# A change to a kernel

A Trainium2 kernel in raw Bass. Each change is traced through the code before it is run; then its result is given, and at the end why.

## The inputs

From the reference program:

~~~python
D_MODEL = 1024
BATCH = 1
SEQ = 256
DEPTH = 1
CHUNK = 64
N_META = 16
Q_BLOCK = 128
ROPE_THETA = 10000.0
NORM_EPS = 1e-6
NEG_INF = -1e30
FOX_HEADS = 8
FOX_HEAD_DIM = 64
DSA_HEADS = 8
Q_RANK = 256
KV_RANK = 128
QK_NOPE_DIM = 64
QK_ROPE_DIM = 32
V_HEAD_DIM = 64
IDX_HEADS = 4
IDX_HEAD_DIM = 64
IDX_ROPE_DIM = 32
IDX_TOPK_MAX = 256
N_EXPERTS = 32
TOP_K = 4
D_EXPERT = D_MODEL
SWIGLU_ALPHA = 1.702
SWIGLU_LIMIT = 7.0
EXPERT_BLOCK = 128
FOX_WIDTH = FOX_HEADS * FOX_HEAD_DIM
DSA_WIDTH = DSA_HEADS * V_HEAD_DIM
IN_SPLITS = (FOX_WIDTH, FOX_WIDTH, FOX_WIDTH, FOX_HEADS, Q_RANK, KV_RANK, QK_ROPE_DIM, IDX_HEAD_DIM, IDX_HEADS, D_MODEL, D_MODEL)
D_IN = sum(IN_SPLITS)
kernel_name = 'hybrid_fox_dsa_moe_meta_layer'
_drawn_inputs = setup_inputs
def setup_inputs(seed: int = 0) -> dict:
    key = jax.random.key(seed)
    ks = jax.random.split(key, 24)
    f32 = jnp.float32
    L = DEPTH
    def nrm(k, shape, scale):
        return jax.random.normal(k, shape, f32) * scale
    def gain(k, shape):
        return 1.0 + 0.02 * jax.random.normal(k, shape, f32)
    return {
        'x': nrm(ks[0], (BATCH, SEQ, D_MODEL), 1.0),
        'meta_tokens': nrm(ks[1], (N_META, D_MODEL), 1.0),
        'norm_mix_g': gain(ks[2], (L, D_MODEL)),
        'w_in': nrm(ks[3], (L, D_MODEL, D_IN), D_MODEL ** -0.5),
        'b_forget': nrm(ks[4], (L, FOX_HEADS), 0.1),
        'q_norm_g': gain(ks[5], (L, Q_RANK)),
        'w_uq': nrm(ks[6], (L, Q_RANK, DSA_HEADS * (QK_NOPE_DIM + QK_ROPE_DIM)), Q_RANK ** -0.5),
        'kv_norm_g': gain(ks[7], (L, KV_RANK)),
        'w_uk': nrm(ks[8], (L, DSA_HEADS, QK_NOPE_DIM, KV_RANK), KV_RANK ** -0.5),
        'w_uv': nrm(ks[9], (L, DSA_HEADS, KV_RANK, V_HEAD_DIM), KV_RANK ** -0.5),
        'w_qidx': nrm(ks[10], (L, Q_RANK, IDX_HEADS * IDX_HEAD_DIM), Q_RANK ** -0.5),
        'kidx_ln_g': gain(ks[11], (L, IDX_HEAD_DIM)),
        'kidx_ln_b': nrm(ks[12], (L, IDX_HEAD_DIM), 0.02),
        'w_branch_a': nrm(ks[13], (L, FOX_WIDTH, D_MODEL), FOX_WIDTH ** -0.5),
        'w_branch_b': nrm(ks[14], (L, DSA_WIDTH, D_MODEL), DSA_WIDTH ** -0.5),
        'w_out': nrm(ks[15], (L, D_MODEL, D_MODEL), D_MODEL ** -0.5),
        'norm_ffn_g': gain(ks[16], (L, D_MODEL)),
        'w_router': nrm(ks[17], (L, D_MODEL, N_EXPERTS), D_MODEL ** -0.5),
        'b_router': nrm(ks[18], (L, N_EXPERTS), 0.01),
        'w_gate_up': nrm(ks[19], (L, N_EXPERTS, D_MODEL, 2 * D_EXPERT), D_MODEL ** -0.5),
        'b_gate_up': nrm(ks[20], (L, N_EXPERTS, 2 * D_EXPERT), 0.01),
        'w_down': nrm(ks[21], (L, N_EXPERTS, D_EXPERT, D_MODEL), D_EXPERT ** -0.5),
        'b_down': nrm(ks[22], (L, N_EXPERTS, D_MODEL), 0.01),
        'norm_final_g': gain(ks[23], (D_MODEL,)),
    }
def setup_inputs(seed=0):
    import zlib
    import numpy as np
    out = dict(_drawn_inputs(seed))
    spreads = {}
    factors = {'kv_norm_g': 3.241, 'b_gate_up': 8.0, 'b_down': 8.0, 'norm_final_g': 2.904}
    for name, (base, spread) in spreads.items():
        noise = np.random.default_rng([zlib.crc32(name.encode()), seed]).standard_normal(out[name].shape)
        drawn = base * np.exp(spread * noise) if base else spread * noise
        out[name] = jnp.asarray(drawn.astype(out[name].dtype))
    for name, factor in factors.items():
        out[name] = (out[name] * factor).astype(out[name].dtype)
    return out
~~~

## The kernel

This version passes the check below. Parts that the changes do not touch are left out, as marked.

~~~python
import concourse.bass as bass
from concourse import mybir
from contextlib import ExitStack
P = 128
D = 1024
SEQ = 256
META = 16
KEYS = META + SEQ
CH = D // P
HEADS = 8
HD = 64
NOPE, ROPE = 64, 32
QK = NOPE + ROPE
QRANK, KVRANK = 256, 128
IH, ID = 4, 64
TOPK_SEL = 64
EXPERTS, TOPK = 32, 4
ARENA = 32352
CAP = 64
PAIRS = EXPERTS // 2
RCOLS = EXPERTS + 2
EPS = 1e-6
# ... lines 23 to 26 left out
MID = 8 + QRANK + KVRANK + ROPE + ID + IH
# ... lines 28 to 31 left out
TILES = [(P, META), (P, META + P), (META, 0)]
WIDTH = [META + P, META + 2 * P]
K_ID, K_LT, K_ONE, K_FM, K_CM, K_IOTA, K_COS, K_SIN = 0, 128, 256, 384, 656, 928, 992, 1040
K_THR = 1088
KCOLS = 1092
# ... lines 37 to 39 left out
GU_ROWS = 4
DN_ROWS = 2 * GU_ROWS
EWIDTH = GU_ROWS * 2 * D
ESLOT = 2 * NSLOT * SLOT // EWIDTH
GU_LOADS = CH // GU_ROWS
EXPERT_LOADS = GU_LOADS + 1
# ... lines 46 to 48 left out
QWIDTH = EWIDTH // QUARTERS
UNROLL = 2
TURN_LOADS = 2 * UNROLL * EXPERT_LOADS
TURN_USES = TURN_LOADS // ESLOT
# ... lines 53 to 59 stand in the diff
KEPT_EXPERT = 2 * UNROLL * KEPT_TURN + 1
# ... lines 61 to 65 left out
BIAS_TURN = KEPT_TURN + 1
# ... lines 67 to 69 left out
V_MIX, V_FFN, V_Q, V_KV, V_ROWS = 0, 8, 16, 18, 19
# ... lines 71 to 105 left out
def build(nc, x, meta, w_in, b_forget, w_uq, w_uk, w_uv, w_qidx, kln_g, kln_b, w_a, w_b, w_out,
# ... lines 107 to 114 left out
    with ctx:
        def sb(name, cols, dt=f32):
            return ctx.enter_context(nc.sbuf_tensor(name, [P, cols], dt))
        def sem(name):
            return ctx.enter_context(nc.semaphore(name))
        ring = sb("ring", NSLOT * SLOT)
        kst = sb("kst", KCOLS)
        h1 = sb("h1", 2 * D)
        vT = sb("vT", V_ROWS)
# ... lines 124 to 127 left out
        st = sb("st", 64)
# ... lines 129 to 136 left out
        def take(n):
            at[0] += n
            assert at[0] <= ARENA, at[0]
            return arena[:, at[0] - n:at[0]]
# ... lines 141 to 197 left out
        prm = [late[:, 512 + n * P:512 + (n + 1) * P] for n in range(2)]
# ... lines 199 to 205 stand in the diff
        braw = [hT[32 * n:32 * n + EXPERTS, D:2 * D] for n in (1, 2)]
# ... lines 207 to 212 left out
        xg = squares.rearrange("p (c j) -> p c j", c=CH)
        pick = take(2 * P).rearrange("p (t j) -> p t j", t=2)
        pickg = take(4 * CAP).rearrange("p (e t j) -> p e t j", e=2, t=2)
# ... lines 216 to 224 left out
        bdn = arena[0:EXPERTS, kept_at[at_merged]:kept_at[at_merged] + D]
# ... lines 226 to 232 stand in the diff
        gfin = more[:, 3 * D:4 * D]
        ident = kst[:, K_ID:K_ID + P]
# ... lines 235 to 238 left out
        iota = kst[:, K_IOTA:K_IOTA + CAP]
        thr = kst[:, K_THR:K_THR + SEQ // CAP]
        cos = kst[:, K_COS:K_COS + 48].rearrange("p (t n) -> p t n", t=3)
        sin = kst[:, K_SIN:K_SIN + 48].rearrange("p (t n) -> p t n", t=3)
        psum = ctx.enter_context(nc.psum_tensor("psum", [P, 8 * 512], f32))
# ... lines 244 to 249 stand in the diff
        s_vec2 = sem("latent_vectors_loaded")
        s_idn = sem("identity_loaded")
        s_kst = sem("constants_loaded")
        s_bias = sem("biases_loaded")
        s_mixw = sem("small_mixer_weights_loaded")
        s_btf = sem("biases_transposed")
        s_bT = sem("biases_in_sbuf")
# ... lines 257 to 300 left out
        s_hss = sem("h_squares_summed")
# ... lines 302 to 308 stand in the diff
        s_rank = sem("ranks_counted")
# ... lines 310 to 313 left out
        s_np = sem("pass_count_ready")
# ... lines 315 to 322 stand in the diff
        s_pick = sem("pick_ready")
        s_pkg = sem("gated_picks_ready")
        s_gath = sem("pair_gathered")
        s_xg0 = sem("first_quarter_of_first_gather_in_sbuf")
        s_xg = sem("gathered_in_sbuf")
        s_pgf = sem("gated_pick_transposed")
        s_pgt = sem("gated_pick_in_sbuf")
        s_glu = sem("glu_clamped")
        s_lin = sem("features_of_odd_expert_out_of_psum")
        s_low = sem("features_of_even_expert_out_of_psum")
# ... lines 333 to 347 stand in the diff
        s_ach = sem("scalar_step")
# ... lines 349 to 367 left out
        def cols(first, n):
            return slice(first, first + n) if isinstance(first, int) else bass.ds(first, n)
        def strided(row, c, j):
            return row.rearrange("q (b p j) -> q b j p", p=P, j=j)[:, c // j, c % j, :]
        def slot(n):
            return ring[:, (n % NSLOT) * SLOT:(n % NSLOT + 1) * SLOT]
        def eslot(k):
            home, n = divmod(k % ESLOT, ESLOT // 2)
            return (ring if home else more)[:, n * EWIDTH:(n + 1) * EWIDTH]
# ... lines 377 to 390 left out
        def _(sp):
# ... lines 392 to 548 left out
                    whole_pass(b)
# ... lines 550 to 557 stand in the diff
# ... lines 558 to 563 left out
            for dst, src in ((bfor, b_forget), (klng, kln_g), (klnb, kln_b), (brt, b_router)):
                pool.dma_start(dst[:], src.broadcast_to([P, dst.shape[1]])).then_inc(s_late, 16)
            pool.dma_start(kst[:, P:KCOLS], consts[:, P:KCOLS]).then_inc(s_kst, 16)
# ... lines 567 to 583 left out
        def _(sc):
# ... lines 585 to 679 left out
            for i, (b, t, h) in enumerate(ITEMS):
# ... lines 681 to 687 left out
                if i % 2 == 1:
                    name = ("gate", i // 2)
                    dst = (gaS if i < 16 else gbS)[:, i // 2 % CH, :]
# ... lines 691 to 695 left out
# ... lines 696 to 710 stand in the diff
                              bias=st[:, 24 + t:25 + t]).then_inc(s_rex, 1)
            sc.wait_ge(s_np, 1)
            n_pass = sc.value_load(npi[0:1, 0:1], min_val=1, max_val=SEQ // CAP)
            def rows_out(tb, o, home, read=None):
                slot_done(sc, tb, o)
                if read is not None:
                    sc.wait_ge(s_act, read)
                sc.activation(gl.rearrange("q (b j p) -> q b j p", p=P, j=DN_ROWS),
                              banks(home, home + 2).rearrange("q (b p j) -> q b j p", p=P, j=DN_ROWS),
                              ACT.Copy).then_inc(s_gl, 1)
# ... lines 721 to 755 stand in the diff
                              ACT.Copy).then_inc(s_bT, 1)
                sigmoid(b * EXPERTS)
# ... lines 758 to 762 left out
                sc.activation(gT, bank[1][0:EXPERTS, 0:2 * P], ACT.Copy).then_inc(s_gT, 1)
# ... lines 764 to 767 left out
                tb = sc.snap(b * TURNS + (TURNS - 1))
                expert_pair(tb, 0, False)
# ... lines 770 to 787 stand in the diff
# ... lines 788 to 792 left out
            def scaled(dst, src, vec, cols):
                return v.tensor_tensor(dst, src, vec.unsqueeze(2).broadcast_to([P] + cols), ALU.mult)
# ... lines 795 to 824 left out
            def scaled_features(t):
                rows, col = TILES[t]
                wait_emptied(dve, ("xT", t, 1))
                dve.wait_ge(s_rb, t + 1)
# ... lines 829 to 834 stand in the diff
                          job_bank("vec")[:, V_FFN:V_Q].rearrange("p (j b) -> p b j", j=GU_ROWS))
            empty_end(v.tensor_copy(vT[:, 0:V_FFN], job_bank("vec")[:, 0:V_FFN]), "vec")
# ... lines 837 to 976 left out
            for m in range(4):
# ... lines 978 to 986 left out
# ... lines 987 to 1009 stand in the diff
            msk = rk[:, 192:256]
            def add_projected(t, n):
                name = ("out", t, n)
                wait_filled(dve, name)
                dst = h1[:, t * D + 512 * n:t * D + 512 * (n + 1)]
                empty_end(v.tensor_tensor(dst, dst, job_bank(name), ALU.add), name)
            def features_out(t, n):
                name = ("hT", t, n)
                wait_filled(dve, name)
                src = job_bank(name).rearrange("p (c k) -> p c k", c=4)
# ... lines 1020 to 1027 stand in the diff
                dve.wait_ge(s_hri, t + 1)
            def choose(t):
# ... lines 1030 to 1039 left out
                v.tensor_scalar(st[:, 24 + t:25 + t], m8[:, 0:1], -1.0, None, ALU.mult).then_inc(s_rmx, 1)
            def rank_tile(t):
                dve.wait_ge(s_rank, t + 1)
# ... lines 1043 to 1049 stand in the diff
            add_projected(1, 0)
# ... lines 1051 to 1062 left out
            link(v.tensor_reduce(st[:, 49:50], st[:, 52:56], AX.X, ALU.add))
            v.tensor_copy(npi[:], st[:, 49:50]).then_inc(s_np, 1)
            dve.wait_ge(s_np, 1)
            n_pass = dve.value_load(npi[0:1, 0:1], min_val=1, max_val=SEQ // CAP)
            bias = biasT[:].rearrange("p (m e) -> p m e", e=EXPERTS)
            STEPS, FIRST_STEPS = 3, 1 + 4 + 4
            TURN_STEPS = 2 * UNROLL * STEPS
            PASS_STEPS = FIRST_STEPS + (EXPERTS - 1) * STEPS + 1
            def gate_weights(mlink, b):
                dve.wait_ge(s_rex, 2)
# ... lines 1073 to 1075 left out
                mlink(v.tensor_tensor(gt3, ex.rearrange("p (t e) -> p t e", t=2),
# ... lines 1077 to 1082 stand in the diff
                    step[0] += 1
# ... lines 1084 to 1098 stand in the diff
                    return v.tensor_tensor(dst.rearrange("p (m j) -> p m j", m=8), src,
                                           bias[:, m:m + 8, cols(e, 1)].broadcast_to([P, 8, CAP]), ALU.add)
                dve.wait_ge(s_tf, x + 1)
                mlink(with_bias(glu, rows[:, :, 0:CAP], 0))
                if read is None:
                    mlink(with_bias(lin, rows[:, :, CAP:2 * CAP], 8))
                else:
                    with_bias(lin, rows[:, :, CAP:2 * CAP], 8).then_inc(read, 1)
                v.tensor_scalar(glu, glu, 7.0, None, ALU.min).then_inc(s_glu, 1)
                if read is not None:
                    dve.wait_ge(read, count)
                mlink(v.tensor_scalar(lin, lin, 7.0, -7.0, ALU.min, ALU.max))
            def activated(mlink, x, glu=glu):
# ... lines 1112 to 1176 stand in the diff
                    mlink = expert_steps(dve.snap(b * PASS_STEPS + j * TURN_STEPS + FIRST_STEPS))
                    for u in range(UNROLL):
                        expert_pair(mlink, tb, u, j, False)
                j = TURNS - 1
# ... lines 1181 to 1197 stand in the diff
            tr = nc.tensor.transpose
            def loaded(n):
                pe.wait_ge(slot_loaded[n % NSLOT], 16 * (n // NSLOT + 1))
            def used(last, n):
                last.then_inc(wide_used[n % ESLOT], 1)
# ... lines 1203 to 1511 left out
            def route(t, n):
                wait_emptied(pe, ("hT", t, n))
                wrv = wr[:].rearrange("p (c e) -> p c e", c=CH)
                for c in range(4 * n, 4 * n + 4):
                    ins = mm(bank[7 - t][:, 0:EXPERTS], hT[:, c, t * P:(t + 1) * P], wrv[:, c, :],
# ... lines 1517 to 1531 stand in the diff
            for t in range(2):
# ... lines 1533 to 1562 left out
            residual_features(1, 1)
# ... lines 1564 to 1570 stand in the diff
            mm(rb[:, 96:128], ltri, mk[1], start=False, stop=False)
            mm(rb[:, 128:160], ones, mk[1], start=False, stop=True).then_inc(s_rank, 1)
# ... lines 1573 to 1588 stand in the diff
                idx = GU_LOADS + o
# ... lines 1590 to 1593 left out
# ... lines 1594 to 1608 stand in the diff
                        arrived(tb, o + k)
                        if o + k == GU_LOADS - 1 and e == 1:
                            pe.wait_ge(s_ahead, ahead[1])
                    if c == CH - 1:
                        before_end()
                    idx = GU_LOADS + o + k
                    w = eslot(idx)[:, 2 * j * D:2 * (j + 1) * D]
                    is_kept = kept is not None and k == 1 and j >= KEPT_FROM[kept]
                    if is_kept and kept == 0 and j == KEPT_FROM[0]:
                        pe.wait_ge(s_kept, kept_loads[0])
                    for n in range(2):
                        for h in range(2):
                            part = w[:, h * D + n * 512:h * D + (n + 1) * 512]
                            if is_kept:
                                piece = kept_at[KEPT_BASE[kept] + (j - KEPT_FROM[kept]) * 4 + 2 * h + n]
# ... lines 1624 to 1644 stand in the diff
                else:
                    arrived(tb, o)
                idx = GU_LOADS + o
# ... lines 1648 to 1692 stand in the diff
# ... lines 1693 to 1695 left out
                elif left == 0 and q == QUARTERS - 1:
                    pe.wait_ge(s_seventh, ahead[0])
                elif q < QUARTERS - 1:
                    pe.wait_ge(quarter_loaded[left, q], ahead[0])
                else:
                    pe.wait_ge(wide_loaded[idx % ESLOT], b * (16 * PASS_USES) + 16 * PASS_USES)
            def end_down(idx, b, c0, c1, home, rows):
                for c in range(c0, c1):
                    end_part(idx, c, CH, b)
                    ins = down_chunk(c, eslot(idx)[:, c * D:(c + 1) * D], c == 0, c == CH - 1, home, rows)
                    if c % 2 == 1:
                        used(ins, idx)
            def last_pair(tb, b):
                u = UNROLL - 1
# ... lines 1710 to 1761 stand in the diff
                    expert_pair(tb, u, False, u)
                for t in range(2):
# ... lines 1764 to 1777 stand in the diff
                        expert_pair(tb, u)
# ... lines 1779 to 1787 stand in the diff
# ... lines 1788 to 1797 left out
    half = ROPE // 2
    inv = (np.float32(10000.0) ** (-np.arange(half, dtype=np.float32) / np.float32(half))).astype(np.float32)
    for t, (rows, col) in enumerate(TILES):
# ... lines 1801 to 1826 left out
~~~

## The check

Each version is built for the chip and then run in the instruction-level simulator with its race detector on. The run must end, and the outputs must be finite and agree with the reference within bounds. A version can fail by a data race, a semaphore race, a deadlock, NaN or inf, wrong values, a read of memory that it has not written, or a refusal by the build. The simulator fills memory that was never written with NaN and refuses most reads of bytes that still belong to an earlier tile.

## Change 1, to the kernel above

~~~diff
--- before.py
+++ after.py
@@ -53,7 +53,7 @@
 TURNS = PAIRS // UNROLL
 KEPT_TURN = 5
 PIECE = 512
-KEPT_FROM = (1, 2)
+KEPT_FROM = (1, 1)
 KEPT_PIECES = [(GU_ROWS - j) * 2 * D // PIECE for j in KEPT_FROM]
 KEPT_BASE = (KEPT_PIECES[1], 0)
 KEPT_LOADS = 5
@@ -199,7 +199,6 @@
         pM = [late[0:META, 1024 * n:1024 * n + 2 * SEQ].rearrange("p (u k) -> p u k", u=2) for n in range(2)]
         logf = logf.rearrange("p (a n) -> p a n", a=4)
         at[0] = 0
-        hs = take(2 * D).rearrange("p (t n) -> p t n", t=2)
         hT = take(2 * D)
         gl, glu, lin = hT[:, 0:D], hT[:, D:D + 512], hT[:, D + 512:2 * D]
         sg = gl[:, 0:512]
@@ -226,7 +225,10 @@
         pickgT = wr[:]
         glu_end, pickgT_end = squares[:, 0:512], squares[:, 512:512 + 2 * P]
         gT = kst[0:EXPERTS, K_LT:K_LT + 2 * P]
+        ident_once = kst[:, K_ONE:K_ONE + P]
         yr = kst[:, K_FM:K_FM + 512]
+        unused = yr
+        zeros, eps = st[:, 40:42], st[:, 62:63]
         OUT_COLS = (slice(0, 256), slice(256, D))
         fin = more[:, 0:2 * D].rearrange("p (t n) -> p t n", t=2)
         spare = more[:, 2 * D:3 * D]
@@ -244,6 +246,9 @@
         bank = [psum[:, n * 512:(n + 1) * 512] for n in range(8)]
         def banks(a, b):
             return psum[:, a * 512:b * 512]
+        ODD, EVEN, SUMS = 0, 2, 4
+        def total(t):
+            return banks(SUMS + 2 * t, SUMS + 2 * t + 2)
         s_x = [sem(f"x_tile{t}_loaded") for t in range(3)]
         s_first = sem("first_half_of_first_weights_loaded")
         s_vec = sem("feature_vectors_loaded")
@@ -302,7 +307,6 @@
         s_hms = sem("h_mean_square_ready")
         s_hsd = sem("h_deviation_ready")
         s_hri = sem("h_scale_ready")
-        s_hs = sem("h_scaled")
         s_three = sem("third_quarter_of_projection_done")
         s_half = sem("first_half_of_projection_done")
         s_rt = sem("router_products_ready")
@@ -315,8 +319,6 @@
         s_bdn = sem("down_biases_loaded")
         s_gzf = sem("gates_transposed")
         s_gT = sem("gates_by_expert_in_sbuf")
-        s_bm = sem("gated_down_biases_ready")
-        s_ba = [sem(f"down_biases_of_tile{t}_added") for t in range(2)]
         s_gl = sem("gate_up_rows_in_sbuf")
         s_tf = sem("gate_up_transposed")
         s_pick0 = sem("first_pick_ready")
@@ -333,15 +335,13 @@
         s_sig = sem("sigmoid_ready")
         s_act = sem("activation_ready")
         s_y = sem("down_rows_in_sbuf")
-        s_sc = sem("rows_scattered")
-        s_acc = [sem(f"rows_of_tile{t}_added") for t in range(2)]
+        s_sum = [sem(f"rows_of_tile{t}_complete_in_psum") for t in range(2)]
+        s_begun = sem("pass_begun")
         s_fss = sem("final_squares_summed")
-        s_fms = sem("final_mean_square_ready")
         s_fsd = sem("final_deviation_ready")
         s_fri = sem("final_scale_ready")
-        s_bank = sem("first_bank_of_tile_holds_last_rows")
-        s_fg = sem("rows_of_tile1_times_gain")
-        s_fin = sem("output_rows_of_tile0_ready")
+        s_fg = sem("rows_of_tile0_times_gain")
+        s_fin0 = sem("output_rows_of_tile0_ready")
         s_fin1 = sem("output_rows_of_tile1_ready")
         s_out = sem("output_stored")
         s_dch = sem("vector_step")
@@ -550,8 +550,8 @@
             sp.wait_ge(wide_used[0], n_pass * (QUARTERS * PASS_USES))
             sp.dma_start(gfin, norm_final_g.rearrange("(a n) -> a n", a=1).broadcast_to([P, D])).then_inc(s_gfin, 16)
             for n, col in enumerate(OUT_COLS):
-                sp.wait_ge(s_fin, n + 1)
-                sp.dma_start(out[0, 0:P, col], fin[:, 0, col]).then_inc(s_out, 16)
+                sp.wait_ge(s_fin1, n + 1)
+                sp.dma_start(out[0, P:2 * P, col], fin[:, 1, col]).then_inc(s_out, 16)
             sp.wait_ge(s_out, 64)
         @block.gpsimd
         def _(pool):
@@ -696,15 +696,14 @@
             sc.activation(st[:, 60:61], st[:, 61:62], ACT.Sqrt)
             for t in range(2):
                 for n in range(2):
+                    k = 2 * t + n
                     wait_emptied(sc, ("out", t, n))
-                sc.activation(hs[:, t, :], h1[:, t * D:(t + 1) * D], ACT.Square,
-                              accum_out=st[:, 20 + t:21 + t]).then_inc(s_hss, 1)
+                    sc.activation(unused, h1[:, 512 * k:512 * (k + 1)], ACT.Square,
+                                  accum_out=st[:, 36 + k:37 + k]).then_inc(s_hss, 1)
+                    sc.wait_ge(s_hss, k + 1)
                 sc.wait_ge(s_hms, t + 1)
-                sc.activation(st[:, 22 + t:23 + t], st[:, 22 + t:23 + t], ACT.Sqrt).then_inc(s_hsd, 1)
-                sc.wait_ge(s_hri, t + 1)
-                sc.activation(hs[:, t, :].rearrange("q (b j p) -> q b j p", p=P, j=GU_ROWS),
-                              h1[:, t * D:(t + 1) * D].rearrange("q (b p j) -> q b j p", p=P, j=GU_ROWS),
-                              ACT.Copy, scale=st[:, 22 + t:23 + t]).then_inc(s_hs, 1)
+                sc.activation(st[:, 22 + t:23 + t], st[:, 22 + t:23 + t], ACT.Sqrt, scale=1.0 / D,
+                              bias=eps).then_inc(s_hsd, 1)
             for t in range(2):
                 sc.wait_ge(s_rmx, t + 1)
                 sc.activation(rk[:, 64 + 32 * t:96 + 32 * t], rk[:, 32 * t:32 * t + 32], ACT.Exp,
@@ -721,35 +720,39 @@
             def sigmoid(x, src=glu):
                 sc.wait_ge(s_glu, x + 1)
                 sc.activation(sg, src, ACT.Sigmoid, scale=1.702).then_inc(s_sig, 1)
-            def pick_out(x, home, dst=pickgT):
-                sc.wait_ge(s_pgf, x + 1)
-                sc.activation(dst[0:CAP, :], bank[home][0:CAP, 0:2 * P], ACT.Copy)
-                sc.activation(dst[CAP:2 * CAP, :], bank[home][0:CAP, 0:2 * P], ACT.Copy).then_inc(s_pgt, 1)
+            def pick_out(home, col=0, dst=pickgT):
+                src = bank[home][0:CAP, col:col + 2 * P]
+                sc.activation(dst[0:CAP, :], src, ACT.Copy)
+                sc.activation(dst[CAP:2 * CAP, :], src, ACT.Copy).then_inc(s_pgt, 1)
             def down_out(tb, o, home):
                 slot_done(sc, tb, o)
                 sc.activation(yr, bank[home], ACT.Copy).then_inc(s_y, 1)
             def expert_pair(tb, u, last):
                 a = tb * (2 * UNROLL) + 2 * u
                 o = 2 * EXPERT_LOADS * u
-                rows_out(tb, o + 1, 2, a + 1)
-                pick_out(a, 7)
+                rows_out(tb, o + 1, ODD, a + 1)
                 if last:
-                    pick_out(a + 1, 6, pickgT_end)
+                    sc.wait_ge(s_pgf, a + 2)
+                    pick_out(EVEN + 1)
+                    pick_out(EVEN + 1, 2 * P, pickgT_end)
                     sigmoid(a + 1, glu_end)
-                    down_out(tb, o + 2, 1)
-                    down_out(tb, o + 3, 0)
+                    down_out(tb, o + 2, EVEN)
+                    down_out(tb, o + 3, ODD)
                     return
-                down_out(tb, o + 2, 1)
+                sc.wait_ge(s_pgf, a + 1)
+                pick_out(EVEN + 1)
+                down_out(tb, o + 2, EVEN)
                 sigmoid(a + 1)
-                rows_out(tb, o + 4, 2, a + 2)
-                pick_out(a + 1, 7)
-                down_out(tb, o + 5, 1)
+                rows_out(tb, o + 4, EVEN, a + 2)
+                sc.wait_ge(s_pgf, a + 2)
+                pick_out(ODD + 1)
+                down_out(tb, o + 5, ODD)
                 sigmoid(a + 2)
             with sc.Fori(0, n_pass) as b:
-                sc.wait_ge(s_low, b * PAIRS + 1)
+                sc.wait_ge(s_begun, b + 1)
                 for n in range(2):
                     sc.dma_start(braw[n], b_gu[0, :, n * D:(n + 1) * D]).then_inc(s_bias, 16)
-                rows_out(sc.snap(b * TURNS), -1, 6)
+                rows_out(sc.snap(b * TURNS), -1, EVEN)
                 sc.wait_ge(s_btf, b + 1)
                 sc.activation(biasT[:].rearrange("p (h n) -> p h n", h=2),
                               banks(0, 2).rearrange("p (h n) -> p h n", h=2)[:, :, 0:CH * EXPERTS],
@@ -770,18 +773,16 @@
                 expert_pair(tb, 1, True)
             sc.activation(st[:, 60:61], st[:, 61:62], ACT.Sqrt)
             for t in range(2):
-                sc.wait_ge(s_acc[t], n_pass * EXPERTS)
-                sc.activation(spare, h1[:, t * D:(t + 1) * D], ACT.Square,
-                              accum_out=st[:, 28 + t:29 + t]).then_inc(s_fss, 1)
+                sc.wait_ge(s_sum[t], n_pass)
+                sc.activation(spare, total(t), ACT.Square, accum_out=st[:, 28 + t:29 + t]).then_inc(s_fss, 1)
                 sc.wait_ge(s_fss, t + 1)
-            sc.wait_ge(s_fms, 1)
-            sc.activation(st[:, 30:32], st[:, 30:32], ACT.Sqrt).then_inc(s_fsd, 1)
+            sc.activation(st[:, 30:32], st[:, 28:30], ACT.Sqrt, scale=1.0 / D, bias=eps).then_inc(s_fsd, 1)
             sc.wait_ge(s_fri, 1)
             sc.wait_ge(s_fg, 1)
             for n, col in enumerate(OUT_COLS):
-                sc.activation(fin[:, 1, col], fin[:, 1, col], ACT.Copy, scale=st[:, 31:32]).then_inc(s_fin1, 1)
-                sc.wait_ge(s_fin1, n + 1)
-                sc.dma_start(out[0, P:2 * P, col], fin[:, 1, col]).then_inc(s_out, 16)
+                sc.activation(fin[:, 0, col], fin[:, 0, col], ACT.Copy, scale=st[:, 30:31]).then_inc(s_fin0, 1)
+                sc.wait_ge(s_fin0, n + 1)
+                sc.dma_start(out[0, 0:P, col], fin[:, 0, col]).then_inc(s_out, 16)
         @block.vector
         def _(dve):
             v = nc.vector
@@ -829,6 +830,8 @@
                 v.tensor_tensor(xnT[:, :, col:col + rows], xr[:, :, t * P:(t + 1) * P],
                                 bank[7 - t][:, 0:P].unsqueeze(1).broadcast_to([P, CH, P]), ALU.mult).then_inc(s_xn, 1)
             dve.wait_ge(s_clear, 1)
+            v.memset(zeros, 0.0)
+            v.memset(eps, EPS)
             input_scale(0)
             wait_filled(dve, "vec")
             v.tensor_copy(vT[:, V_FFN:V_Q].rearrange("p (b j) -> p b j", j=GU_ROWS),
@@ -987,23 +990,23 @@
                 v.tensor_tensor(a, a, b_, ALU.add).then_inc(s_mg, 1)
             rk3 = rank[:].rearrange("p (t e) -> p t e", t=2)
             gt3 = gates[:].rearrange("p (t e) -> p t e", t=2)
-            def pick_tile(t, col):
-                return v.tensor_tensor(pick[:, t, :].rearrange("p (e j) -> p e j", e=2),
-                                       iota.unsqueeze(1).broadcast_to([P, 2, CAP]),
-                                       rk3[:, t, col].unsqueeze(2).broadcast_to([P, 2, CAP]), ALU.is_equal)
-            def pick_pair(col):
-                pick_tile(0, col)
-                return pick_tile(1, col)
+            def pick_tile(t, first):
+                for e in range(2):
+                    ins = v.tensor_scalar(pick[:, t, e * CAP:(e + 1) * CAP], iota, rk3[:, t, cols(first + e, 1)],
+                                          st[:, 22 + t:23 + t], ALU.is_equal, ALU.mult)
+                return ins
+            def pick_pair(first):
+                pick_tile(0, first)
+                return pick_tile(1, first)
             def gathered_first(n):
                 dve.wait_ge(s_gath, n * 2 + 1)
                 for k in range(2):
                     scaled(xg[:, 2 * k:2 * k + 2, :], bank[0][:, 256 * k:256 * (k + 1)].rearrange("p (c j) -> p c j", c=2),
                            vT[:, V_FFN + 2 * k:V_FFN + 2 * k + 2], [2, P]).then_inc(s_xg if k else s_xg0, 1)
-            def gathered(n, first=0):
-                for k in range(first, 2):
-                    dve.wait_ge(s_gath, n * 2 + (k + 1))
-                    scaled(xg[:, 4 * k:4 * k + 4, :], bank[k].rearrange("p (c j) -> p c j", c=4),
-                           vT[:, V_FFN + 4 * k:V_FFN + 4 * k + 4], [4, P]).then_inc(s_xg, 1)
+            def gathered(n, k, home):
+                dve.wait_ge(s_gath, n * 2 + (k + 1))
+                scaled(xg[:, 4 * k:4 * k + 4, :], bank[home].rearrange("p (c j) -> p c j", c=4),
+                       vT[:, V_FFN + 4 * k:V_FFN + 4 * k + 4], [4, P]).then_inc(s_xg, 1)
             lg = rk[:, 0:64].rearrange("p (t e) -> p t e", t=2)
             ex = rk[:, 64:128]
             wk = rk[:, 128:192]
@@ -1020,8 +1023,8 @@
                 empty_end(scaled(hT[:, 4 * n:4 * n + 4, t * P:(t + 1) * P], src,
                                  vT[:, V_FFN + 4 * n:V_FFN + 4 * n + 4], [4, P]), name)
             def row_scale(t):
-                dve.wait_ge(s_hss, t + 1)
-                v.tensor_scalar(st[:, 22 + t:23 + t], st[:, 20 + t:21 + t], 1.0 / D, EPS, ALU.mult,
+                dve.wait_ge(s_hss, 2 * t + 2)
+                v.tensor_tensor(st[:, 22 + t:23 + t], st[:, 36 + 2 * t:37 + 2 * t], st[:, 37 + 2 * t:38 + 2 * t],
                                 ALU.add).then_inc(s_hms, 1)
                 dve.wait_ge(s_hsd, t + 1)
                 v.reciprocal(st[:, 22 + t:23 + t], st[:, 22 + t:23 + t]).then_inc(s_hri, 1)
@@ -1043,7 +1046,7 @@
                 v.scalar_tensor_tensor(rk3[:, t, 0:EXPERTS], bank[7][:, 64 + 32 * t:96 + 32 * t], RANK0,
                                        msk[:, 32 * t:32 * t + 32], ALU.add, ALU.mult).then_inc(s_rkt, 1)
                 dve.wait_ge(s_rkt, t + 1)
-                pick_tile(t, slice(0, 2)).then_inc(s_pick0, 1)
+                pick_tile(t, 0).then_inc(s_pick0, 1)
             add_projected(0, 0)
             add_projected(0, 1)
             features_out(0, 0)
@@ -1077,6 +1080,7 @@
                                       st[:, 26:28].unsqueeze(2).broadcast_to([P, 2, EXPERTS]), ALU.mult))
                 dve.wait_ge(s_bT, b + 1)
                 v.tensor_scalar(gz, gt3, st[:, 50:51], None, ALU.mult)
+                v.tensor_scalar(ident_once, ident, st[:, 50:51], None, ALU.mult)
             def expert_steps(first):
                 step = [0]
                 def mlink(ins):
@@ -1084,15 +1088,13 @@
                     ins.then_inc(s_moe, 1)
                     dve.wait_ge(s_moe, first + step[0])
                 return mlink
-            def picks(mlink, g, pair):
+            def picks(g, pair):
                 for e in range(2):
                     for t in range(2):
-                        ins = v.tensor_tensor(pickg[:, e, t, :], pick[:, t, e * CAP:(e + 1) * CAP],
-                                              gt3[:, t, cols(pair + e, 1)].broadcast_to([P, CAP]), ALU.mult)
+                        ins = v.tensor_scalar(pickg[:, e, t, :], iota, rk3[:, t, cols(pair + e, 1)],
+                                              gt3[:, t, cols(pair + e, 1)], ALU.is_equal, ALU.mult)
                 ins.then_inc(s_pkg, 1)
-                dve.wait_ge(s_pkg, g + 1)
-                pick_pair(cols(pair + 2, 2)).then_inc(s_pick, 1)
-                dve.wait_ge(s_pick, g + 1)
+                pick_pair(pair + 2).then_inc(s_pick, 1)
             def clamped(mlink, x, e, home, read=None, count=None, glu=glu):
                 rows = banks(home, home + 2).rearrange("p (m j) -> p m j", m=8)
                 def with_bias(dst, src, m):
@@ -1112,65 +1114,37 @@
                 dve.wait_ge(s_sig, x + 1)
                 mlink(v.scalar_tensor_tensor(lin, lin, 1.0, glu, ALU.add, ALU.mult))
                 v.tensor_tensor(glu, lin, sg, ALU.mult).then_inc(s_act, 1)
-            def add_rows(x):
-                for t in range(2):
-                    dve.wait_ge(s_sc, x * 2 + (t + 1))
-                    half = h1[:, t * D:(t + 1) * D]
-                    v.tensor_tensor(half, half, banks(4 + 2 * t, 6 + 2 * t), ALU.add).then_inc(s_acc[t], 1)
-                for t in range(2):
-                    dve.wait_ge(s_acc[t], x + 1)
-            def add_last_rows(x, b):
-                for t in range(2):
-                    for n in range(2):
-                        if n == 0:
-                            dve.wait_ge(s_bank, b * 2 + (t + 1))
-                        else:
-                            dve.wait_ge(s_sc, x * 2 + (t + 1))
-                        part = h1[:, t * D + n * 512:t * D + (n + 1) * 512]
-                        ins = v.tensor_tensor(part, part, bank[4 + 2 * t + n], ALU.add)
-                    ins.then_inc(s_acc[t], 1)
-                for t in range(2):
-                    dve.wait_ge(s_acc[t], x + 1)
-            def expert_pair(mlink, tb, u, j, last, b=None):
+            def expert_pair(mlink, tb, u, j, last):
                 g = tb * UNROLL + u
                 x = tb * (2 * UNROLL) + 2 * u
                 pair = j * (2 * UNROLL) + 2 * u
-                picks(mlink, g, pair)
+                picks(g, pair)
                 if last:
-                    clamped(mlink, x + 1, pair + 1, 4, s_lin, g + 1, glu_end)
+                    clamped(mlink, x + 1, pair + 1, ODD, s_lin, g + 1, glu_end)
                     activated(mlink, x + 1, glu_end)
                     mlink(v.tensor_scalar(rank[:], rank[:], -float(CAP), None, ALU.add))
-                    add_rows(x)
-                    add_last_rows(x + 1, b)
                     return
-                gathered(g + 1)
-                add_rows(x)
-                clamped(mlink, x + 1, pair + 1, 4, s_lin, g + 1)
+                gathered(g + 1, 0, EVEN)
+                gathered(g + 1, 1, ODD)
+                clamped(mlink, x + 1, pair + 1, ODD, s_lin, g + 1)
                 activated(mlink, x + 1)
-                clamped(mlink, x + 2, pair + 2, 2, s_low, g + 2)
-                add_rows(x + 1)
+                clamped(mlink, x + 2, pair + 2, EVEN, s_low, g + 2)
                 activated(mlink, x + 2)
             with dve.Fori(0, n_pass) as b:
                 gathered_first(b * PAIRS)
-                gathered(b * PAIRS, 1)
+                gathered(b * PAIRS, 1, 1)
                 mlink = expert_steps(dve.snap(b * PASS_STEPS))
-                v.memset(st[:, 51:52], 0.0).then_inc(s_low, 1)
+                v.memset(st[:, 51:52], 0.0).then_inc(s_begun, 1)
                 mlink(v.tensor_scalar(rk3[:, :, EXPERTS:RCOLS], rk3[:, :, 0:2], -float(CAP), None, ALU.add))
                 gate_weights(mlink, b)
                 x = b * EXPERTS
-                clamped(mlink, x, 0, 4)
+                clamped(mlink, x, 0, EVEN, s_low, b * PAIRS + 1)
                 activated(mlink, x)
                 with dve.Fori(0, BIAS_TURN) as j:
                     tb = dve.snap(b * TURNS + j)
                     mlink = expert_steps(dve.snap(b * PASS_STEPS + j * TURN_STEPS + FIRST_STEPS))
                     for u in range(UNROLL):
                         expert_pair(mlink, tb, u, j, False)
-                for t in range(2):
-                    dve.wait_ge(s_bm, b * 2 + (t + 1))
-                    half = h1[:, t * D:(t + 1) * D]
-                    v.tensor_tensor(half, half, banks(4 + 2 * t, 6 + 2 * t), ALU.add).then_inc(s_ba[t], 1)
-                for t in range(2):
-                    dve.wait_ge(s_ba[t], b + 1)
                 v.memset(st[:, 50:51], 0.0)
                 with dve.Fori(BIAS_TURN, TURNS - 1) as j:
                     tb = dve.snap(b * TURNS + j)
@@ -1181,17 +1155,16 @@
                 tb = dve.snap(b * TURNS + j)
                 mlink = expert_steps(dve.snap(b * PASS_STEPS + j * TURN_STEPS + FIRST_STEPS))
                 expert_pair(mlink, tb, 0, j, False)
-                expert_pair(mlink, tb, 1, j, True, b)
+                expert_pair(mlink, tb, 1, j, True)
             dve.wait_ge(s_gfin, 16)
-            v.tensor_tensor(fin[:, 1, :], h1[:, D:2 * D], gfin, ALU.mult).then_inc(s_fg, 1)
-            dve.wait_ge(s_fss, 2)
-            v.tensor_scalar(st[:, 30:32], st[:, 28:30], 1.0 / D, EPS, ALU.mult, ALU.add).then_inc(s_fms, 1)
+            dve.wait_ge(s_fss, 1)
+            v.tensor_tensor(fin[:, 0, :], total(0), gfin, ALU.mult).then_inc(s_fg, 1)
             dve.wait_ge(s_fsd, 1)
             v.reciprocal(st[:, 30:32], st[:, 30:32]).then_inc(s_fri, 1)
             dve.wait_ge(s_fri, 1)
             for col in OUT_COLS:
-                v.scalar_tensor_tensor(fin[:, 0, col], h1[:, col], st[:, 30:31], gfin[:, col],
-                                       ALU.mult, ALU.mult).then_inc(s_fin, 1)
+                v.scalar_tensor_tensor(fin[:, 1, col], total(1)[:, col], st[:, 31:32], gfin[:, col],
+                                       ALU.mult, ALU.mult).then_inc(s_fin1, 1)
         @block.tensor
         def _(pe):
             mm = nc.tensor.matmul
@@ -1517,15 +1490,17 @@
                              start=c == 0, stop=c == CH - 1)
                 if n == 1:
                     ins.then_inc(s_rt, 1)
-            def gather(k):
+            def tokens_of(t, c):
+                return strided(h1[:, t * D:(t + 1) * D], c, GU_ROWS)
+            def gather(k, home):
                 for c in range(4):
                     for t in range(2):
-                        ins = mm(bank[k][:, c * P:(c + 1) * P], hs[:, t, (4 * k + c) * P:(4 * k + c + 1) * P],
+                        ins = mm(bank[home][:, c * P:(c + 1) * P], tokens_of(t, 4 * k + c),
                                  pick[:, t, :], start=t == 0, stop=t == 1)
                 ins.then_inc(s_gath, 1)
             def gather_first(t, k):
                 for c in range(4):
-                    ins = mm(bank[k][:, c * P:(c + 1) * P], hs[:, t, (4 * k + c) * P:(4 * k + c + 1) * P],
+                    ins = mm(bank[k][:, c * P:(c + 1) * P], tokens_of(t, 4 * k + c),
                              pick[:, t, :], start=t == 0 and c == 0, stop=t == 1 and c == 3)
                 if t == 1:
                     ins.then_inc(s_gath, 1)
@@ -1564,7 +1539,6 @@
             route(1, 0)
             route(1, 1)
             pe.wait_ge(s_pick0, 1)
-            pe.wait_ge(s_hs, 1)
             wait_emptied(pe, last_jobs[0])
             gather_first(0, 0)
             pe.wait_ge(s_mask, 2)
@@ -1573,16 +1547,19 @@
             wait_emptied(pe, last_jobs[1])
             gather_first(0, 1)
             pe.wait_ge(s_pick0, 2)
-            pe.wait_ge(s_hs, 2)
             gather_first(1, 0)
             pe.wait_ge(s_np, 1)
             n_pass = pe.value_load(npi[0:1, 0:1], min_val=1, max_val=SEQ // CAP)
             gather_first(1, 1)
             for n in range(2, ROT):
                 wait_emptied(pe, last_jobs[n])
-            def features(x, home):
+            for n in range(4):
+                mm(bank[SUMS + n][:, 0:2], ident, zeros, start=True, stop=True)
+            def features(x, home, begun=None):
                 pe.wait_ge(s_gl, x + 1)
                 for m in range(CH):
+                    if begun is not None and m == CH - 1:
+                        pe.wait_ge(s_bT, begun)
                     ins = tr(bank[home + m // 4][:, (m % 4) * P:(m % 4 + 1) * P], gl[:, m * P:(m + 1) * P], ident)
                 ins.then_inc(s_tf, 1)
             def arrived(tb, o):
@@ -1594,15 +1571,14 @@
             def first_half(o):
                 left = PASS_LOADS - 1 - (TURNS - 1) * TURN_LOADS - GU_LOADS - o
                 pe.wait_ge(half_loaded[left], ahead[0])
-            def gate_up(tb, o, e, home, fresh, between, before_end, kept=None, ending=False,
-                        first_pass_rows=None):
+            def gate_up(tb, o, e, home, before_end, kept=None, ending=False, first_rows=None, first_whole=None):
                 for c in range(CH):
                     k, j = divmod(c, GU_ROWS)
-                    if c == 0 and first_pass_rows is not None:
-                        pe.wait_ge(s_xg0, first_pass_rows)
-                    elif c == (2 if first_pass_rows is not None else 0) or c == 4:
-                        if fresh is not None:
-                            pe.wait_ge(s_xg, fresh + (c // 4 + 1))
+                    if first_rows is not None:
+                        if c == 0:
+                            pe.wait_ge(s_xg0, first_rows)
+                        elif c == 2 or c == 4:
+                            pe.wait_ge(s_xg, first_whole + c // 4 + 1)
                     if ending and j == 0:
                         first_half(o + k)
                     if j == (GU_ROWS // 2 if ending else 0):
@@ -1624,21 +1600,19 @@
                                 part = arena[:, piece:piece + PIECE]
                             ins = mm(bank[home + n][h * CAP:(h + 1) * CAP, :], xg[:, c, e * CAP:(e + 1) * CAP],
                                      part, start=c == 0, stop=c == CH - 1)
-                        if c == n == 0 and first_pass_rows is not None:
+                        if c == n == 0 and first_rows is not None:
                             ins.then_inc(s_eighth, 1)
                     used(ins, idx)
-                    if c == 3 and between is not None:
-                        between()
-            def pick_rows(x, e, home=7):
+            def pick_rows(e, home, col=0):
                 for t in range(2):
-                    ins = tr(bank[home][0:CAP, t * P:(t + 1) * P], pickg[:, e, t, :], ident)
+                    ins = tr(bank[home][0:CAP, col + t * P:col + (t + 1) * P], pickg[:, e, t, :], ident)
                 ins.then_inc(s_pgf, 1)
-            def down_chunk(c, w, first, last, home=1, rows=glu):
+            def down_chunk(c, w, first, last, home, rows=glu):
                 for n in range(2):
                     ins = mm(bank[home][n * CAP:(n + 1) * CAP, :], rows[:, c * CAP:(c + 1) * CAP],
                              w[:, n * 512:(n + 1) * 512], start=first, stop=last)
                 return ins
-            def down(tb, o, x, ending=False):
+            def down(tb, o, x, home, ending=False):
                 pe.wait_ge(s_act, x + 1)
                 if ending:
                     first_half(o)
@@ -1648,45 +1622,45 @@
                 for c in range(CH):
                     if ending and c == CH // 2:
                         arrived(tb, o)
-                    ins = down_chunk(c, eslot(idx)[:, c * D:(c + 1) * D], c == 0, c == CH - 1)
+                    ins = down_chunk(c, eslot(idx)[:, c * D:(c + 1) * D], c == 0, c == CH - 1, home)
                     if c % 2 == 1:
                         used(ins, idx)
-            def scatter(x, picked=pickgT, each_bank=False):
+            def add_to_sum(t, n, rows, values):
+                return mm(bank[SUMS + 2 * t + n], rows, values, start=False, stop=False, skip_group_check=True)
+            def scatter(x, picked=pickgT, complete=False):
                 pe.wait_ge(s_pgt, x + 1)
                 pe.wait_ge(s_y, x + 1)
                 for t in range(2):
                     for n in range(2):
-                        ins = mm(bank[4 + 2 * t + n], picked[n * CAP:(n + 1) * CAP, t * P:(t + 1) * P],
-                                 yr[n * CAP:(n + 1) * CAP, :], start=True, stop=True)
-                        if each_bank and n == 0:
-                            ins.then_inc(s_bank, 1)
-                    ins.then_inc(s_sc, 1)
+                        ins = add_to_sum(t, n, picked[n * CAP:(n + 1) * CAP, t * P:(t + 1) * P],
+                                         yr[n * CAP:(n + 1) * CAP, :])
+                    if complete:
+                        ins.then_inc(s_sum[t], 1)
             ahead, passes, kept_loads = [None, None], [None], [None]
             def expert_pair(tb, u, ending=False, kept=None):
                 g = tb * UNROLL + u
                 x = tb * (2 * UNROLL) + 2 * u
                 o = 2 * EXPERT_LOADS * u
-                def odd_features():
-                    pe.wait_ge(s_acc[0], x + 1)
-                    features(x + 1, 4)
-                def even_gates():
+                def picks_ready():
+                    pe.wait_ge(s_low, g + 1)
                     pe.wait_ge(s_pkg, g + 1)
-                def even_rows_added():
-                    for t in range(2):
-                        pe.wait_ge(s_acc[t], x + 1)
-                pe.wait_ge(s_low, g + 1)
-                gate_up(tb, o, 1, 2, None, None, even_gates, kept, ending)
-                pick_rows(x, 0)
-                down(tb, o + 2, x, ending)
-                pe.wait_ge(s_pick, g + 1)
-                gather(0)
-                pe.wait_ge(s_y, x + 1)
-                gather(1)
+                    pe.wait_ge(s_pick, g + 1)
+                def odd_features_read():
+                    pe.wait_ge(s_lin, g + 1)
+                gate_up(tb, o, 1, ODD, picks_ready, kept, ending)
+                gather(0, EVEN)
+                pick_rows(0, EVEN + 1)
+                pe.wait_ge(s_gl, x + 2)
+                gather(1, ODD)
+                pe.wait_ge(s_xg, g * 2 + 3)
+                down(tb, o + 2, x, EVEN, ending)
+                pe.wait_ge(s_xg, g * 2 + 4)
+                features(x + 1, ODD)
                 scatter(x)
-                gate_up(tb, o + 3, 0, 2, g * 2 + 2, odd_features, even_rows_added, None, ending)
-                pick_rows(x + 1, 1)
-                down(tb, o + 5, x + 1, ending)
-                features(x + 2, 2)
+                gate_up(tb, o + 3, 0, EVEN, odd_features_read, None, ending)
+                pick_rows(1, ODD + 1)
+                down(tb, o + 5, x + 1, ODD, ending)
+                features(x + 2, EVEN)
                 scatter(x + 1)
             def end_part(idx, c, parts, b):
                 left, q = PASS_LOADS - 1 - idx, c * QUARTERS // parts
@@ -1710,52 +1684,53 @@
                 g = tb * UNROLL + u
                 x = tb * (2 * UNROLL) + 2 * u
                 first = PASS_LOADS - ESLOT
-                pe.wait_ge(s_low, g + 1)
                 for c in range(CH):
                     k, j = divmod(c, GU_ROWS)
                     idx = first + k
                     end_part(idx, j, GU_ROWS, b)
                     if c == CH - 1:
+                        pe.wait_ge(s_low, g + 1)
                         pe.wait_ge(s_pkg, g + 1)
                     for n in range(2):
                         for h in range(2):
-                            ins = mm(bank[2 + n][h * CAP:(h + 1) * CAP, :], xg[:, c, CAP:2 * CAP],
+                            ins = mm(bank[ODD + n][h * CAP:(h + 1) * CAP, :], xg[:, c, CAP:2 * CAP],
                                      eslot(idx)[:, (2 * j + h) * D + n * 512:(2 * j + h) * D + (n + 1) * 512],
                                      start=c == 0, stop=c == CH - 1)
                     used(ins, idx)
-                pick_rows(x, 0)
-                pick_rows(x + 1, 1, 6)
-                features(x + 1, 4)
+                pick_rows(0, EVEN + 1)
+                pick_rows(1, EVEN + 1, 2 * P)
+                features(x + 1, ODD)
                 pe.wait_ge(s_act, x + 1)
-                end_down(first + 2, b, 0, CH, 1, glu)
+                end_down(first + 2, b, 0, CH, EVEN, glu)
                 pe.wait_ge(s_act, x + 2)
-                end_down(first + 3, b, 0, CH // 4, 0, glu_end)
                 pe.wait_ge(s_lin, g + 1)
+                end_down(first + 3, b, 0, CH // 4, ODD, glu_end)
                 scatter(x)
-                end_down(first + 3, b, CH // 4, CH, 0, glu_end)
-                for t in range(2):
-                    pe.wait_ge(s_acc[t], x + 1)
+                end_down(first + 3, b, CH // 4, CH, ODD, glu_end)
                 scatter(x + 1, pickgT_end, True)
                 pe.wait_ge(s_pick, g + 1)
-                gather(0)
-                gather(1)
+                gather(0, 0)
+                gather(1, 1)
             with pe.Fori(0, n_pass) as b:
                 x = pe.snap(b * EXPERTS)
                 ahead[0] = pe.snap(b * 16 + 16)
                 ahead[1] = pe.snap(b * 32 + 32)
                 arrivals = (QUARTERS, 1, 1)
                 passes[0] = [pe.snap(b * (16 * n) + 16 * n) for n in arrivals]
+                kept_loads[0] = pe.snap(b * (16 * KEPT_LOADS) + 16 * KEPT_LOADS)
                 def biases_loaded():
-                    pe.wait_ge(s_bias, b * 32 + 32)
-                kept_loads[0] = pe.snap(b * (16 * KEPT_LOADS) + 16 * KEPT_LOADS)
-                gate_up(pe.snap(b * TURNS), -GU_LOADS, 0, 6, x, None, biases_loaded,
-                        first_pass_rows=pe.snap(b + 1))
+                    pe.wait_ge(s_bias, ahead[1])
+                gate_up(pe.snap(b * TURNS), -GU_LOADS, 0, EVEN, biases_loaded, first_rows=pe.snap(b + 1),
+                        first_whole=x)
                 bias_features()
-                features(x, 4)
+                features(x, EVEN, b + 1)
                 with pe.Fori(0, KEPT_TURN) as j:
                     tb = pe.snap(b * TURNS + j)
                     for u in range(UNROLL):
                         expert_pair(tb, u)
+                for t in range(2):
+                    for n in range(2):
+                        add_to_sum(t, n, ident_once, h1[:, t * D + n * 512:t * D + (n + 1) * 512])
                 passes[0] = None
                 tb = pe.snap(b * TURNS + KEPT_TURN)
                 for u in range(UNROLL):
@@ -1764,14 +1739,10 @@
                     ins = tr(bank[1][0:EXPERTS, t * P:(t + 1) * P], gz[:, t, :], ident)
                 ins.then_inc(s_gzf, 1)
                 pe.wait_ge(s_bdn, ahead[0])
-                for t in range(2):
-                    pe.wait_ge(s_acc[t], x + 4 * BIAS_TURN)
                 pe.wait_ge(s_gT, b + 1)
                 for t in range(2):
                     for n in range(2):
-                        ins = mm(bank[4 + 2 * t + n], gT[:, t * P:(t + 1) * P], bdn[:, n * 512:(n + 1) * 512],
-                                 start=True, stop=True)
-                    ins.then_inc(s_bm, 1)
+                        add_to_sum(t, n, gT[:, t * P:(t + 1) * P], bdn[:, n * 512:(n + 1) * 512])
                 with pe.Fori(BIAS_TURN, TURNS - 1) as j:
                     tb = pe.snap(b * TURNS + j)
                     for u in range(UNROLL):
@@ -1779,9 +1750,6 @@
                 tb = pe.snap(b * TURNS + (TURNS - 1))
                 expert_pair(tb, 0, True)
                 last_pair(tb, b)
-                for t in range(2):
-                    pe.wait_ge(s_acc[t], x + EXPERTS)
-                    pe.wait_ge(s_ba[t], b + 1)
 _INS = ['x', 'meta_tokens', 'w_in', 'b_forget', 'w_uq', 'w_uk', 'w_uv', 'w_qidx', 'kidx_ln_g', 'kidx_ln_b',
         'w_branch_a', 'w_branch_b', 'w_out', 'norm_mix_g', 'norm_ffn_g', 'q_norm_g', 'kv_norm_g',
         'w_router', 'b_router', 'w_gate_up', 'b_gate_up', 'w_down', 'b_down', 'norm_final_g']
~~~

### Trace

1. Hunks in order.
- `KEPT_FROM` becomes (1, 1): pieces of the kept expert and `KEPT_BASE` change.
- `hs` leaves the arena, so `hT` starts at column 0.
- `ident_once` is laid at `kst` 256:384, `unused` over `yr`, and `zeros`/`eps` in `st` 40:42 and 62:63.
- PSUM roles are ODD = 0, EVEN = 2, SUMS = 4, and `total(t)` is banks 4–5 or 6–7.
- Semaphores `s_hs`, `s_bm`, `s_ba`, `s_sc`, `s_acc`, `s_bank`, `s_fms`, `s_fin` go; `s_sum`, `s_begun`, `s_fin0` come.
- SP stores tile 1.
- ACT: squares by halves, sqrt with scale and bias, new bank homes, `s_begun`, final squares out of PSUM.
- DVE: `zeros`/`eps` memsets, picks scaled by `st` 22+t, `gathered` by home, `ident_once`, `picks` without links, `clamped` of expert 0 with `s_low`, no `add_rows`, final rows from PSUM.
- PE: gather from `h1`, clearing matmuls, `add_to_sum`, reordered pairs, no end waits.

2. Kept pieces: (4-1)*2048/512 = 12 for each of the two loads, so 24 against 20 before, and `KEPT_BASE` is (12, 0). The 4 additional pieces are 2048 columns, exactly the width of the removed `hs`. `kept_at` and the arena overlays are built in omitted lines, so the exact places are not decided here.

3. Does `ident_once` collide with `ones` or `gT`? `gT` covers `kst` 128:384 on partitions 0–31, overlapping `ident_once`. PE reads `ones` before the rank products raise `s_rank`, well before `gate_weights`. PE reads `ident_once` after turn KEPT_TURN-1. `gT` is written by ACT only after the transposes that raise `s_gzf`, later in PE order. The next pass rewrites `ident_once` after `s_bT` b+1, which follows that pass's bias transposes. Closed by `s_gzf` and `s_bT`.

4. Row scale: halves k = 0..3 go to `st` 36..39. DVE waits `s_hss` at 2t+2 (2, then 4), adds, raises `s_hms`; ACT takes sqrt(sum/D + eps), and DVE inverts it. The retained `dve.wait_ge(s_hri, t + 1)` orders the reciprocal before the scalar read in `pick_tile`. The gather now multiplies raw `h1` by picks that hold the scale, with the same stride-4 columns as the old `hs` layout. The values agree.

5. Accumulation in banks 4–7: four matmuls with `start=True` write columns 0:2 from `zeros`. The Trainium skill's PSUM page says such a matmul clears the written bits of the whole 2 KiB bank on the quadrants it writes, leaving data. All 128 partitions are written, so all bits clear; columns 0:2 are set with zero. Later `start=False` matmuls overwrite once, then add. Rank reads of bank 7 precede `s_pick0` 2 and `s_np`, both waited for by PE. This place closes. With `n_pass` above 1, `st` 50 is 0 in later passes, so `h1` enters once.

6. Bank turnover in an inner pair, g = 0, x = 0.
- Odd gate-up fills banks 0–1, and `picks_ready` waits `s_low` 1, so DVE has read banks 2–3.
- `gather(0, EVEN)` fills bank 2, `pick_rows` bank 3, then `s_gl` 2 shows ACT has emptied banks 0–1 before `gather(1, ODD)`.
- `s_xg` 3 frees bank 2 for `down`; `s_xg` 4 frees bank 0 for `features`.
- `scatter` waits `s_pgt` 1 and `s_y` 1, freeing banks 3 and 2 for the even gate-up.

`s_xg` reaches 2 before the pairs and gains 2 for each of 15 pairs: 32 per pass, equal to 2*PAIRS. The counts hold, last trip included, since `last_pair` leaves gathers for the next pass in banks 0 and 1.

7. `s_low`: before, the memset at pass start supplied one increment. Now `clamped(mlink, x, 0, EVEN, s_low, b * PAIRS + 1)` supplies it, and the memset raises `s_begun`. Per pass that is 1 + 15 = 16 = PAIRS, so `s_low` agrees. The same edit alters which branch of `clamped` runs; does the step count of `s_moe` still agree?

8. `mlink` adds 1 to `step[0]`, increments `s_moe`, and waits `first + step[0]`. The constant outside the diff is `STEPS, FIRST_STEPS = 3, 1 + 4 + 4`.
- `clamped` without `read`: links on glu, on lin, on the lin clamp, 3 in all.
- `clamped` with `read`: lin carries `.then_inc(read, 1)` instead of a link, so 2.
- `activated`: one link; its last instruction raises `s_act`.

Inner experts: 2 + 1 = 3 = STEPS. Expert 0 before: 3 + 1 = 4, the last term of the constant. Expert 0 now: 2 + 1 = 3.

9. Could `gate_weights` supply the missing step? Its omitted part is three lines, and its printed part has one link on `gt3`; the new `ident_once` instruction and `gz` carry none. The former code ran, so waits at 9 + 1 were met: at least four links came from there. With three omitted lines and the printed one, four is the count that matches the middle term. The diff adds no link to it.

10. First pass by hand, b = 0. Rank columns link: `s_moe` 1. Gate weights: 5. `clamped` of expert 0: glu 6, lin clamp 7. `activated`: 8. All these waits use first = 0 and pass. Turn j = 0 makes `expert_steps(0 + 0 + 9)`. In `expert_pair`, `picks` and both `gathered` calls carry no link. Then `clamped(mlink, x + 1, ...)` issues glu with an increment: `s_moe` is 9. The wait asks for first + 1 = 10. `s_moe` is the vector engine's own counter; its only printed increment is in `mlink`, and the next one lies behind this wait.

11. What follows: DVE never raises `s_lin` 1 or `s_act` 2. PE stops in the even gate-up at `odd_features_read`, which waits `s_lin` 1, and ACT stops at `sigmoid(1)`. No path feeds `s_moe`.

12. Remaining places, briefly. Final: DVE reads `total(0)` only after `s_fss` 1, so ACT is off banks 4–5 by then. ACT's `total(1)` read uses banks 6–7, and DVE reads these after `s_fsd`, which follows it. `pick_out` reads PSUM and writes SBUF, legal for ScalarE. `tensor_scalar` takes two [P,1] fp32 scalars, which the Trainium skill's VectorE page allows. The register-held column of those scalars is a slight build risk the Trainium skill does not say anything on.

13. Weighing: bank reuse, the cleared accumulators and the gather scale all close. The `s_moe` shortfall of one is met on every schedule in the first turn of the first pass, before any output exists. The forecast is that the vector engine waits for 10 while its counter stands at 9 and the run hangs. Omitted arena overlays remain a far smaller risk.

Verdict before the run: it deadlocks (chance of passing: 4 in 100).

### Result

The version deadlocked.

~~~text
DeadlockException: Deadlock detected!
simulate(): machine quiescent with 26 timeline(s) still parked — deadlock:
  Core 0: DVE waits for an instruction of its own.
  The program has branches, so an instruction said to be still to come may never run.
  Core 0: DVE is stuck at I-5282 (FusedRegOps, just before kernel.py:1101): vector_expert_step (Sem240) is 9 and must be >= 10. DVE I-1986 (TensorScalarPtr, kernel.py:1138) adds 1 on each pass of its loop, and DVE is stuck in that loop at I-5282; 41 more instructions would add to it.
  Core 0: PL is stuck at I-5227 (EventSemaphore, just after kernel.py:582): barrier_Po
~~~

## Trying a fix

Steps 8 to 10 found it: `s_moe` is Sem240, at 9 against 10. `FIRST_STEPS` still counts four links for expert 0, which now makes three. Correcting the constant suits the new `s_low` handshake and also mends `PASS_STEPS`; no other printed step count is stale.

~~~diff
--- before.py
+++ after.py
@@ -1069,5 +1069,5 @@
             n_pass = dve.value_load(npi[0:1, 0:1], min_val=1, max_val=SEQ // CAP)
             bias = biasT[:].rearrange("p (m e) -> p m e", e=EXPERTS)
-            STEPS, FIRST_STEPS = 3, 1 + 4 + 4
+            STEPS, FIRST_STEPS = 3, 1 + 4 + 3
             TURN_STEPS = 2 * UNROLL * STEPS
             PASS_STEPS = FIRST_STEPS + (EXPERTS - 1) * STEPS + 1
~~~

The first turn starts from 8, so its first wait asks for the 9 that the counter holds. A pass then has 8 + 31 * 3 + 1 = 102 links, as `PASS_STEPS` gives, so later turns and passes agree. Nothing past the first turn has run yet: the 24 kept pieces in the arena, the sums in banks 4 to 7 and the final rows could hide a second fault. The printed waits close, so passing is likely. Chance of passing: 85 in 100.

The patched version passed the check.

The run confirms that with a base of 8 every self-wait it reached was met, and that the rest of change 1 passed this check; the patched version was not run on a chip. The patch cures the fault, adds no wait and gives up no part of the change. The 102 links per pass rest on four from `gate_weights`, inferred because three of its lines are left out. How many passes ran is not shown.

## Why change 1 failed

A wait that asks for more than every increment that can come before it never ends. So where an engine waits on a counter that only it raises, the base of a section must not be above the number of links made so far; a base below it would not hang, but each wait could pass before the link that it is meant to cover. That follows from `mlink` in the code. Before the change, expert 0's `clamped` took the branch without `read`, which links the lin bias add, so the hand-written constant was exact. A chip would hang too (not run): the Trainium skill's page on debugging hangs lists unsatisfiable semaphore waits as a cause.

The trace in hindsight. The forecast was right, and steps 8 to 10 decided it. Step 9 rested on left-out lines: the four links of `gate_weights` were inferred from the constant that worked before, and both the reported 9 and the repair to `1 + 4 + 3` agree with four. The patched version differs only in that constant, so the doubts about the arena overlays behind `kept_at`, and about `tensor_scalar` with scalars at a register-held column, are settled for this check. The bank turnover and accumulation of steps 5 and 6 also stand in the patched version.

To carry over. When a call switches to a branch that replaces a linked instruction by one raising another semaphore, recount the increments of the step counter against every hand-written base such as `FIRST_STEPS`. A base one too high makes the next self-wait unreachable.
